# A change to a kernel

A Trainium2 kernel in Tile for eight cores. Each change is traced through the code before it is run; then its result is given, and at the end why.

## The inputs

From the reference program:

~~~python
D_MODEL = 1024
BATCH = 1
SEQ = 256
DEPTH = 2
GRID_W = 64
RET_HEADS = 4
RET_DK = 128
RET_DV = 256
NA_HEADS = 16
NA_DH = 64
NA_WIN_ROWS = 8
NA_WIN_COLS = 16
ML_HEADS = 4
ML_DK = 128
ML_DV = 256
ML_CONV_W = 5
CHUNK = 128
D_FF = -(-8 * D_MODEL // (3 * 256)) * 256
ROPE_BASE = 10000.0
EPS = 1e-6
N_BRANCH = 3
RET_QK = RET_HEADS * RET_DK
RET_V = RET_HEADS * RET_DV
NA_W = NA_HEADS * NA_DH
ML_QK = ML_HEADS * ML_DK
ML_V = ML_HEADS * ML_DV
IN_SPLITS = (RET_QK, RET_QK, RET_V, RET_V, NA_W, NA_W, NA_W, ML_QK, ML_QK, ML_V, ML_V, 4 * ML_HEADS, N_BRANCH * D_MODEL)
IN_W = sum(IN_SPLITS)
kernel_name = "hybrid_retention_natten_mlstm_encoder"
_drawn_inputs = setup_float32
def setup_float32(seed: int = 0) -> dict:
    key = jax.random.key(0)
    ks = jax.random.split(key, 24)
    f32 = jnp.float32
    def nrm(k, shape, scale):
        return jax.random.normal(k, shape, f32) * scale
    x = nrm(ks[0], (BATCH, SEQ, D_MODEL), 1.0)
    norm1_g = 1.0 + nrm(ks[1], (DEPTH, D_MODEL), 0.02)
    w_in = nrm(ks[2], (DEPTH, D_MODEL, IN_W), D_MODEL ** -0.5)
    gate_b = nrm(ks[3], (DEPTH, N_BRANCH * D_MODEL), 0.02)
    ret_base = jnp.log(2.0 ** (5.0 + jnp.arange(RET_HEADS, dtype=f32)) - 1.0)
    ret_decay_logit = ret_base[None, None, :] + nrm(ks[4], (DEPTH, 2, RET_HEADS), 0.1)
    na_rpb = nrm(ks[5], (DEPTH, NA_HEADS, 2 * NA_WIN_ROWS - 1, 2 * NA_WIN_COLS - 1), 0.02)
    ml_conv_w = nrm(ks[6], (DEPTH, ML_CONV_W, 2 * ML_QK), ML_CONV_W ** -0.5)
    ml_conv_b = nrm(ks[7], (DEPTH, 2 * ML_QK), 0.02)
    i_bias = nrm(ks[8], (DEPTH, 2, 1, ML_HEADS), 0.1)
    f_bias = jnp.linspace(3.0, 6.0, ML_HEADS, dtype=f32)[None, None, None, :] + nrm(ks[9], (DEPTH, 2, 1, ML_HEADS), 0.1)
    ml_gate_b = jnp.concatenate([i_bias, f_bias], axis=2)
    ml_norm_g = 1.0 + nrm(ks[10], (DEPTH, ML_V), 0.02)
    w_ret_o = nrm(ks[11], (DEPTH, RET_V, D_MODEL), RET_V ** -0.5)
    w_na_o = nrm(ks[12], (DEPTH, NA_W, D_MODEL), NA_W ** -0.5)
    w_ml_o = nrm(ks[13], (DEPTH, ML_V, D_MODEL), ML_V ** -0.5)
    w_out = nrm(ks[14], (DEPTH, D_MODEL, D_MODEL), D_MODEL ** -0.5)
    norm2_g = 1.0 + nrm(ks[15], (DEPTH, D_MODEL), 0.02)
    w_ffn_up = nrm(ks[16], (DEPTH, D_MODEL, 2 * D_FF), D_MODEL ** -0.5)
    w_ffn_down = nrm(ks[17], (DEPTH, D_FF, D_MODEL), D_FF ** -0.5)
    final_g = 1.0 + nrm(ks[18], (D_MODEL,), 0.02)
    return {"x": x, "norm1_g": norm1_g, "w_in": w_in, "gate_b": gate_b, "ret_decay_logit": ret_decay_logit,
            "na_rpb": na_rpb, "ml_conv_w": ml_conv_w, "ml_conv_b": ml_conv_b, "ml_gate_b": ml_gate_b,
            "ml_norm_g": ml_norm_g, "w_ret_o": w_ret_o, "w_na_o": w_na_o, "w_ml_o": w_ml_o, "w_out": w_out,
            "norm2_g": norm2_g, "w_ffn_up": w_ffn_up, "w_ffn_down": w_ffn_down, "final_g": final_g}
def setup_float32(seed=0):
    import zlib
    import numpy as np
    out = dict(_drawn_inputs(seed))
    spreads = {}
    factors = {'gate_b': 8.0,
     'na_rpb': 35.311,
     'ml_conv_b': 7.303,
     'ml_norm_g': 6.225,
     'norm2_g': 2.674,
     'final_g': 8.469}
    for name, (base, spread) in spreads.items():
        noise = np.random.default_rng([zlib.crc32(name.encode()), seed]).standard_normal(out[name].shape)
        drawn = base * np.exp(spread * noise) if base else spread * noise
        out[name] = __import__('jax').numpy.asarray(drawn.astype(out[name].dtype))
    for name, factor in factors.items():
        out[name] = (out[name] * factor).astype(out[name].dtype)
    return out
def setup_inputs():
    return {k: jnp.asarray(v).astype(jnp.bfloat16) for k, v in setup_float32(0).items()}
~~~

## The kernel

This version passes the check below. Parts that the changes do not touch are left out, as marked.

~~~python
import numpy as np
import ml_dtypes
import concourse.bass as bass
from concourse import mybir
BF = mybir.dt.bfloat16
F32 = mybir.dt.float32
ACT = mybir.ActivationFunctionType
ALU = mybir.AluOpType
AX = mybir.AxisListType
CORES = ("core_a", "core_b", "hbm")
DEPTH, T, D = 2, 256, 1024
FF = 352
EPS = 1e-6
BIG = 1.0e30
NF = 24
def input_shard_spec():
    return {
        "na_rpb": (None, CORES, None, None),
        "w_ret_o": (None, None, CORES),
        "w_na_o": (None, None, CORES),
        "w_ml_o": (None, None, CORES),
        "w_out": (None, None, CORES),
        "w_ffn_down": (None, CORES, None),
        "norm2_g": (None, CORES),
        "final_g": (CORES,),
    }
# ... lines 27 to 74 left out
def kernel(tc, ins, outs):
# ... lines 76 to 83 left out
    def order(later, earlier):
        tc.add_manual_dep(later.ins, earlier.ins.name,
                          mybir.DependencyInfo(mybir.DependencyClass.NoSync, mybir.DependencyReason.DATA), reason="order")
    from contextlib import ExitStack
    with ExitStack() as es:
# ... lines 89 to 93 left out
        s1 = es.enter_context(tc.sbuf_pool(name="work1", bufs=1))
        pm = es.enter_context(tc.psum_pool(name="pm", bufs=4))
        pa = es.enter_context(tc.psum_pool(name="pa", bufs=4))
        def mmt(shape, dt=F32, name="mm"):
            return pm.tile(shape, dt, name=name, tag="mm")
        def att(shape, dt=F32, name="at"):
            return pa.tile(shape, dt, name=name, tag="at")
        IB = cp.tile([128, 128], BF, name="IBT")
        d_id = nc.inline_tensor(np.eye(128, dtype=np.float32).astype(ml_dtypes.bfloat16), name="ident")
        nc.sync.dma_start(out=IB[:], in_=d_id[:, :])
        IB = IB[:]
        XTOK = cp.tile([128, 2, D], BF, name="XTOK")
# ... lines 106 to 108 left out
        VN1 = cp.tile([8, 128], BF, name="VN1")
# ... lines 110 to 113 left out
        PCF = cp.tile([128, NF], F32, name="PCF")
        PCB = cp.tile([128, 2048], BF, name="PCB")
        VR = cp.tile([35, 128], BF, name="VR")
        GBR = cp.tile([128, 48], BF, name="GBR")
# ... lines 118 to 126 left out
        JB, RB = PCB[:, 128:256], PCB[:, 256:384]
        WIN, WNEG = PCB[:, 384:448], PCB[:, 448:512]
        MKF, MKB = PCB[:, 512:640], PCB[:, 640:768]
        CA = PCB[:, 1024:1536].rearrange("p (a t) -> p a t", a=2)
        CS = PCB[:, 1536:2048].rearrange("p (a t) -> p a t", a=2)
        CF = cp.tile([128, 4, 128], F32, name="CF")
        nc.vector.memset(CF[:, 3, :], -1.0)
        IF, NU, NL, NO = (CF[:, i, :] for i in range(4))
        isml, isret, hml, hret = (PCF[:, i:i + 1] for i in range(4))
        hmlq = PCF[:, 16:17]
        ONE = cp.tile([128, 1], BF, name="ONE")
        nc.vector.memset(ONE[:], 1.0)
        LF = cp.tile([128, 2, 4], F32, name="LF")
        nc.vector.memset(LF[:], 0.0)
        FOUR = cp.tile([128, 1], BF, name="FOUR")
        nc.vector.memset(FOUR[:], 4.0)
        ONEF = cp.tile([1, 1], F32, name="ONEF")
        nc.vector.memset(ONEF[:], 1.0)
        NEGC = cp.tile([128, 1], F32, name="NEGC")
        nc.vector.memset(NEGC[:], -3.0e38)
        MH = cp.tile([128, 2], F32, name="MH")
        nc.vector.memset(MH[:], -0.5)
        WZ = cp.tile([128, 512], BF, name="WZ")
        nc.vector.memset(WZ[:], 0.0)
        GFB = cp.tile([128, 128], BF, name="GFB")
        GFF = cp.tile([128, 128], F32, name="GFF")
        PADQ = [ap_.tile([128, 2, T + 4], BF, name=f"PADQ{l}") for l in range(2)]
        for l in range(2):
            nc.vector.memset(PADQ[l][:], 0.0)
        W = []
        pend = []
        def feed(n, after=None):
            for _ in range(n):
                if not pend:
                    return
                for d in pend.pop(0)():
                    if after is not None:
                        tc.add_manual_dep(d.ins, after.ins.name, mybir.DependencyInfo(mybir.DependencyClass.Sync, mybir.DependencyReason.DATA), reason="throttle")
        for l in range(DEPTH):
# ... lines 166 to 168 left out
            def cols(off, n, wl=wl):
                return lambda: wl[:, :, bass.ds(off, n)]
            for name, shape in (("t1", [128, 8, 400]), ("qk", [128, 8, 256]), ("nqk", [128, 8, 256]), ("nb", [128, 2, 6, 64]),
# ... lines 172 to 174 left out
                w[name] = wp.tile(shape, BF, name=f"{name}{l}")
            def add(*parts):
                pend.append(lambda: [nc.sync.dma_start(out=dst, in_=src() if callable(src) else src) for dst, src in parts])
            add((w["t1"][:, :, 384:400], cols(9216, 16)))
            if l == 0:
                feed(1)
                nc.sync.dma_start(out=PCB[:], in_=d_pcb[:, :, :].rearrange("c p f -> p c f")[:, bass.ds(pid, 1), :].rearrange("p c f -> p (c f)"))
                XOT = cp.tile([128, 2, 128], BF, name="XOT")
# ... lines 183 to 209 left out
        EVX = ep.tile([128, 8, T], BF, name="EVX")
        EVX2 = ep.tile([128, 8, T], BF, name="EVX2")
        EVNA = ep.tile([128, 8, T], BF, name="EVNA")
        EVRM = [ep.tile([128, 8, 2, 128], BF, name=f"EVRM{i}") for i in range(2)]
        EVM = [ep.tile([128, 8, 128], BF, name=f"EVM{i}") for i in range(2)]
        EVD = [ep.tile([128, 8, 128], BF, name=f"EVD{i}") for i in range(2)]
        EVS2 = [ep.tile([128, 8], F32, name=f"EVS2{i}") for i in range(2)]
        EVS1 = [ep.tile([128, 8], F32, name=f"EVS1{i}") for i in range(2)]
        XT0 = ep.tile([128, 8, T], BF, name="XT0")
        RSC = ap_.tile([128, 2], F32, name="RSC")
        RSB = ap_.tile([128, T], F32, name="RSB")
        RSH2 = ap_.tile([128, 2], F32, name="RSH2")
        RQ2 = ap_.tile([128, 2], F32, name="RQ2")
        VG1 = cp.tile([128, 8], F32, name="VG1")
        VC = cp.tile([128, 35], F32, name="VC")
        SS = cp.tile([128, 2], F32, name="SS")
        GB4 = cp.tile([128, 2, 2, 2], F32, name="GB4")
        gt = cp.tile([128, 8, 4], F32, name="gt")
        gt2 = cp.tile([128, 4, 4], F32, name="gt2")
        gr2 = cp.tile([128, 4], F32, name="gr2")
        VT = cp.tile([128, 24], F32, name="VT")
        VTB = cp.tile([128, 20], BF, name="VTB")
        VH = cp.tile([128, 10], F32, name="VH")
        xo = ap_.tile([128, T], F32, name="xo")
        EPC = cp.tile([128, 2], F32, name="EPC")
        nc.vector.memset(EPC[:, 0:1], D * EPS / 8)
        nc.vector.memset(EPC[:, 1:2], 4 * D * EPS / 8)
        def rpow(dst, src):
            nc.gpsimd.tensor_tensor(out=dst, in0=src, in1=MH[:, 0:dst.shape[1]], op=ALU.pow)
        def stats_reduce(ev):
            s = sp.tile([128, 1], F32, name="ssum")
            nc.vector.tensor_reduce(out=s[:], in_=ev[:], axis=AX.X, op=ALU.add)
            return s[:]
        def build_dg(l, q, eng):
            if q == 0:
                W[l]["dg"] = wp.tile([128, 10, 128], BF, name=f"DG{l}")
            eng.tensor_tensor(out=W[l]["dg"][:, q * 5:q * 5 + 5, :], in0=IB.unsqueeze(1).to_broadcast([128, 5, 128]),
                              in1=VTB[:, q * 10 + l * 5:q * 10 + l * 5 + 5].unsqueeze(2).to_broadcast([128, 5, 128]), op=ALU.mult)
        def build_nb(l):
            eng = nc.gpsimd
            nbv = W[l]["nb"][:].rearrange("p h r c -> p (h r) c")
            eng.tensor_tensor(out=nbv, in0=nbv, in1=WNEG.unsqueeze(1).to_broadcast([128, 12, 64]), op=ALU.add)
        def build_ng(l):
            nc.gpsimd.tensor_scalar(out=W[l]["ng"][:], in0=W[l]["ng"][:], scalar1=hml, scalar2=None, op0=ALU.mult)
        def build_w4(l):
            W4 = s1.tile([128, 8, 4], BF, name="W4")
            w4t = s1.tile([128, 8, 4, 4], BF, name="w4t")
            nc.vector.tensor_tensor(out=w4t[:], in0=W[l]["t1"][:, :, 384:400].rearrange("p k (a h) -> p k a h", h=4),
                                    in1=PCF[:, 8:12].unsqueeze(1).unsqueeze(1).to_broadcast([128, 8, 4, 4]), op=ALU.mult)
            with nc.allow_low_precision("one-hot select"):
                nc.vector.tensor_reduce(out=W4[:], in_=w4t[:], axis=AX.X, op=ALU.add)
            W[l]["w4"] = W4
        def warm(n):
            ps = att([128, 512], F32, "warm")
            for _ in range(n):
                nc.tensor.matmul(ps[:], WZ[:, 0:128], WZ[:], start=True, stop=True)
        def table(name, after=None):
            pre = nc.scalar.preload_act_table_set(name)
            if after is not None:
                order(pre, after)
            return pre
# ... lines 271 to 273 left out
        junk = s1.tile([128, D], BF, name="junk", tag="P4")
# ... lines 275 to 302 left out
        nc.vector.tensor_tensor(out=g41, in0=g41, in1=gr2[:].unsqueeze(2), op=ALU.add)
        def setup_conv():
            vps = att([128, 24], BF, "vps")
            nc.tensor.transpose(vps[:], VR[0:24, :], IB[0:24, 0:24])
            nc.vector.tensor_scalar(out=VT[:], in0=vps[:], scalar1=isml, scalar2=None, op0=ALU.mult)
            ctr = VT[:, 0:20].rearrange("p (a k) -> p a k", k=5)[:, :, 2:3]
            nc.vector.tensor_scalar(out=ctr, in0=ctr, scalar1=isret, scalar2=None, op0=ALU.add)
            nc.vector.tensor_copy(VTB[:], VT[:, 0:20])
            build_dg(0, 0, nc.vector)
            build_dg(0, 1, nc.gpsimd)
            nc.vector.tensor_scalar(out=VH[:, 0:4], in0=VT[:, 20:24], scalar1=0.5, scalar2=None, op0=ALU.mult)
        def setup_rest():
            vps = att([128, 35], BF, "vps")
            nc.tensor.transpose(vps[:], VR[:], IB[0:35, 0:35])
            nc.vector.tensor_scalar(out=VH[:, 4:10], in0=vps[:, 24:30], scalar1=0.5, scalar2=None, op0=ALU.mult)
            nc.vector.tensor_scalar(out=VC[:, 30:35], in0=vps[:, 30:35], scalar1=32.0, scalar2=None, op0=ALU.mult)
            xps = att([128, T], BF, "xps")
            for b in range(2):
                nc.tensor.transpose(xps[:, b * 128:(b + 1) * 128], XOT[:, b, :], IB)
            nc.scalar.copy(xo[:], xps[:])
        last_act = None
        outs_sh = [EVNA[:], EVX2[:], EVX[:]] + [t[:] for t in EVRM + EVM + EVD + EVS2 + EVS1]
        with tc.collective(replica_groups=[list(range(8))], shared_outs=outs_sh, sems=30) as cc:
            for l in range(DEPTH):
                w = W[l]
                last = l == DEPTH - 1
                XT = EVX if last else XT0
                sem = list(cc.sems)[l * 15:l * 15 + 15]
                def bcast(dst, src, si, pat="R p f -> S p R f", kind="repeat"):
                    inc = cc.remote_dma_broadcast_einops(dst, src, remote_sem=sem[si], **{kind: pat})
                    cc.wait_inc(sem[si], inc, acquire=[dst])
                RSH = s1.tile([128, 2], F32, name="RSH")
                RSR = s1.tile([128, 2], F32, name="RSR")
                VN = s1.tile([128, 2, 384], BF, name="VN")
                G4 = s1.tile([128, 2, 4], F32, name="G4")
                nab = s1.tile([128, 2, 2], F32, name="nab")
                lg = s1.tile([128, 2, 2], F32, name="lg")
                MB_ = s1.tile([128, 2, T], F32, name="MB_")
                AC_ = s1.tile([128, 2, 2], F32, name="AC_")
                ARD = s1.tile([128, 4, 128], F32, name="ARD")
                WW = s1.tile([128, 6, 128], BF, name="WW")
                BC_ = s1.tile([128, 2, 2], F32, name="BC_")
                EM = s1.tile([128, 2, 2], F32, name="EM")
                U1 = s1.tile([128, 2, T], BF, name="U1")
                TH = s1.tile([128, 2, T], BF, name="TH")
                QK = s1.tile([128, 2, T], BF, name="QK")
                M2 = s1.tile([128, 2, T], BF, name="M2")
                NQK = s1.tile([128, 3, T], BF, name="NQK")
                RSBM = s1.tile([128, 2, T], F32, name="RSBM")
                P4 = s1.tile([128, 2, 2, T], BF, name="P4", tag="P4")
                SM = s1.tile([128, 2, 2], F32, name="SM")
                MXN = s1.tile([128, 2, 2], F32, name="MXN")
                RI = s1.tile([128, 2, 2], F32, name="RI")
                PT = s1.tile([128, 2, 2, T], BF, name="PT")
                YNA = s1.tile([128, T], BF, name="YNA")
                GS = s1.tile([128, 2, T], BF, name="GS")
                SW = s1.tile([128, 6, 128], BF, name="SW")
                DN = s1.tile([128, 4], F32, name="DN")
                mv = s1.tile([128, 2, 2], F32, name="mv")
                rv = s1.tile([128, 2], F32, name="rv")
                THM = s1.tile([128, 3, T], BF, name="THM")
                QKP = PADQ[l]
                P = {}
                def proj_t(wt, c0, ps):
                    for k in range(8):
                        nc.tensor.matmul(ps, wt[:, k, c0:c0 + 128], XT[:, k, :], start=(k == 0), stop=(k == 7))
                def gates(b):
                    if b == 0:
                        P["gp"] = att([128, 2, 4], F32, "gp")
                    for k in range(8):
                        nc.tensor.matmul(P["gp"][:, b, :], XT[:, k, b * 128:(b + 1) * 128], w["w4"][:, k, :],
                                         start=(k == 0), stop=(k == 7))
                def t1(b, k0=0, k1=8):
                    if k0 == 0:
                        P["t1", b] = mmt([128, 384], F32, "t1")
                    ps = P["t1", b]
                    for k in range(k0, k1):
                        nc.tensor.matmul(ps[:], XT[:, k, b * 128:(b + 1) * 128], w["t1"][:, k, 0:384],
                                         start=(k == 0), stop=(k == 7))
                def vn(b):
                    if b:
                        nc.scalar.mul(VN[:, b, :], P["t1", b][:], RSC[:, b:b + 1])
                    else:
                        nc.vector.tensor_scalar(out=VN[:, b, :], in0=P["t1", b][:], scalar1=RSC[:, b:b + 1], scalar2=None, op0=ALU.mult)
                def stats(b):
                    rpow(RSC[:, b:b + 1], stats_reduce(EVS1[b]))
                def rsb_mm():
                    ps = P["rsb"] = att([128, T], F32, "rsps")
                    for b in range(2):
                        nc.tensor.matmul(ps[:, b * 128:(b + 1) * 128], RSC[:, b:b + 1].to_broadcast([128, 128]), IF, start=True, stop=True)
                def rsb_ev():
                    nc.vector.tensor_copy(RSB[:], P["rsb"][:])
                def small():
                    nc.gpsimd.tensor_scalar(out=RSH[:], in0=RSC[:], scalar1=0.5, scalar2=None, op0=ALU.mult)
                    nc.gpsimd.tensor_scalar(out=RSR[:], in0=RSC[:], scalar1=hret, scalar2=None, op0=ALU.mult)
                def g4(b):
                    nc.vector.scalar_tensor_tensor(out=G4[:, b, :], in0=P["gp"][:, b, :], scalar=RSC[:, b:b + 1],
                                                   in1=GB4[:, l].rearrange("p a b -> p (a b)"), op0=ALU.mult, op1=ALU.add)
                def lf():
                    xg = G4[:].rearrange("p b (d t) -> p b d t", t=2)[:, :, :, 1]
                    nc.vector.scalar_tensor_tensor(out=nab[:], in0=xg, scalar=-1.0, in1=xg, op0=ALU.mult, op1=ALU.min)
                    nc.scalar.activation(lg[:], nab[:], ACT.Exp)
                    e2 = nc.scalar.activation(lg[:], lg[:], ACT.Ln, bias=1.0)
                    table("exp_and_others", e2)
                    nc.vector.scalar_tensor_tensor(out=LF[:, :, 0:2].rearrange("p d b -> p b d"), in0=xg, scalar=0.0, in1=lg[:], op0=ALU.min, op1=ALU.subtract)
                def qk(i):
                    if i == 0:
                        P["qk"] = mmt([128, 2, T], F32, "qk")
                    proj_t(w["qk"], i * 128, P["qk"][:, i, :])
                def qkp():
                    nc.vector.tensor_tensor(out=QKP[:, :, 2:2 + T], in0=P["qk"][:], in1=RSB[:].unsqueeze(1).to_broadcast([128, 2, T]), op=ALU.mult)
                def arow():
                    bcp = att([128, 2, 2], F32, "bcp")
                    bcf = bcp[:].rearrange("p a b -> p (a b)")
                    lff = LF[:].rearrange("p a b -> p (a b)")
                    nc.tensor.matmul(bcf, NU, lff[:, 0:4], start=True, stop=False)
                    nc.tensor.matmul(bcf[:, 2:4], NL, lff[:, 4:6], start=False, stop=False)
                    nc.tensor.matmul(bcf[:, 1:3], NO, lff[:, 0:6:5], start=False, stop=True)
                    nc.vector.tensor_tensor(out=AC_[:], in0=bcp[:], in1=G4[:].rearrange("p b (d t) -> p t d b", t=2)[:, 0], op=ALU.add)
                def arow2():
                    ps = P["arow"] = att([128, 2, T], F32, "arow")
                    for d in range(2):
                        for b in range(2):
                            nc.tensor.matmul(ps[:, d, b * 128:(b + 1) * 128], AC_[:, d, b:b + 1].to_broadcast([128, 128]), IF, start=True, stop=True)
                def scan(d):
                    if d == 0:
                        nc.vector.tensor_tensor_scan(out=MB_[:, 0, :], data0=NEGC[:].to_broadcast([128, T]), data1=P["arow"][:, 0, :], initial=-3.0e38, op0=ALU.max, op1=ALU.max)
                    else:
                        P["scan"] = nc.vector.tensor_tensor_scan(out=MB_[:, 1, ::-1], data0=NEGC[:].to_broadcast([128, T]), data1=P["arow"][:, 1, ::-1], initial=-3.0e38, op0=ALU.max, op1=ALU.max)
                def ard():
                    nc.scalar.activation(WW[:, 4, :], MB_[:, 0, 128:256], ACT.Exp, bias=AC_[:, 0, 0:1], scale=-1.0)
                    nc.scalar.activation(WW[:, 5, :], MB_[:, 1, 0:128], ACT.Exp, bias=AC_[:, 1, 1:2], scale=-1.0)
                    for d in range(2):
                        for b in range(2):
                            nc.vector.scalar_tensor_tensor(out=ARD[:, d * 2 + b, :], in0=MB_[:, d, b * 128:(b + 1) * 128],
                                                           scalar=AC_[:, d, b:b + 1], in1=MKF if d == 0 else MKB, op0=ALU.subtract, op1=ALU.max)
                def wwx():
                    nc.scalar.activation(WW[:, 0:4, :], ARD[:], ACT.Exp, scale=-1.0)
                def mcp():
                    ps = P["mcp"] = att([128, 2, 2], F32, "mcp")
                    for d in range(2):
                        for b in range(2):
                            nc.tensor.matmul(ps[:, d, b:b + 1], MB_[0:1, d, b * 128:(b + 1) * 128], ONEF[:], start=True, stop=True)
                def emx():
                    nc.vector.tensor_tensor(out=BC_[:], in0=AC_[:], in1=G4[:].rearrange("p b (d t) -> p t d b", t=2)[:, 0], op=ALU.subtract)
                    nc.vector.tensor_tensor(out=BC_[:], in0=BC_[:], in1=P["mcp"][:], op=ALU.subtract)
                    nc.scalar.activation(EM[:], BC_[:], ACT.Exp)
                def conv():
                    u1 = P["u1"] = mmt([128, 2, T], F32, "u1")
                    for i in range(2):
                        for k in range(5):
                            nc.tensor.matmul(u1[:, i, :], w["dg"][:, i * 5 + k, :], QKP[:, i, k:k + T], start=(k == 0), stop=(k == 4))
                    u2 = P["u2"] = mmt([128, 2, T], F32, "u2")
                    nc.tensor.matmul(u2[:], RB, QKP[:, :, 2:2 + T], start=True, stop=True)
                def th():
                    for i in range(2):
                        ci = l * 2 + i
                        nc.scalar.activation(TH[:, i, :], P["u1"][:, i, :], ACT.Tanh, bias=VH[:, ci:ci + 1], scale=0.5)
                    for i in range(2):
                        ci = l * 2 + i
                        nc.scalar.activation(U1[:, i, :], P["u1"][:, i, :], ACT.Identity, bias=VT[:, 20 + ci:21 + ci])
                def qkx():
                    nc.vector.tensor_tensor(out=M2[:], in0=P["u2"][:], in1=CS, op=ALU.mult)
                    for i in range(2):
                        nc.vector.scalar_tensor_tensor(out=TH[:, i, :], in0=TH[:, i, :], scalar=hmlq if i == 0 else hml, in1=CA[:, i, :], op0=ALU.mult, op1=ALU.add)
                    nc.vector.tensor_tensor(out=TH[:], in0=TH[:], in1=U1[:], op=ALU.mult)
                    nc.vector.tensor_tensor(out=QK[:], in0=TH[:], in1=M2[:], op=ALU.add)
                def stm():
                    st = P["st"] = att([128, 2, T], F32, "st")
                    for jb in range(2):
                        nc.tensor.matmul(st[:, jb, :], QK[:, 1, jb * 128:(jb + 1) * 128], QK[:, 0, :], start=True, stop=True)
                def nqk():
                    ps = P["nqk"] = mmt([128, 2, T], F32, "nqk")
                    for i in range(2):
                        proj_t(w["nqk"], i * 128, ps[:, i, :])
                def rsbm():
                    for h in range(2):
                        nc.scalar.mul(RSBM[:, h, :], P["rsb"][:], PCF[:, 17 + h:18 + h])
                def nqke():
                    nc.vector.tensor_tensor(out=NQK[:, 0:2, :], in0=P["nqk"][:, 0, :].unsqueeze(1).to_broadcast([128, 2, T]), in1=RSBM[:], op=ALU.mult)
                    nc.vector.tensor_tensor(out=NQK[:, 2, :], in0=P["nqk"][:, 1, :], in1=RSB[:], op=ALU.mult)
                def score(h):
                    ps = P["S", h] = att([128, 2, T], F32, "S")
                    for qb in range(2):
                        nc.tensor.matmul(ps[:, qb, :], NQK[:, h, qb * 128:(qb + 1) * 128], NQK[:, 2, :], start=True, stop=False)
                        nc.tensor.matmul(ps[:, qb, :], JB, w["nb"][:, h, 2 - 2 * qb:6 - 2 * qb, :].rearrange("p r c -> p (r c)"),
                                         start=False, stop=True)
                def smax(h):
                    ps = P["S", h]
                    P["mx"] = nc.vector.tensor_reduce(out=MXN[:, h, :], in_=ps[:], axis=AX.X, op=ALU.max, negate=True)
                    for qb in range(2):
                        nc.scalar.activation(P4[:, h, qb, :], ps[:, qb, :], ACT.Exp, bias=MXN[:, h, qb:qb + 1],
                                             accum_out=SM[:, h, qb:qb + 1])
                def sdiv(h):
                    nc.vector.reciprocal(RI[:, h, :], SM[:, h, :])
                    for qb in range(2):
                        nc.vector.tensor_scalar(out=P4[:, h, qb, :], in0=P4[:, h, qb, :], scalar1=RI[:, h, qb:qb + 1],
                                                scalar2=None, op0=ALU.mult)
                def ptr(h):
                    pt = att([128, 2, T], BF, "pt")
                    for kb in range(2):
                        for qb in range(2):
                            nc.tensor.transpose(pt[:, kb, qb * 128:(qb + 1) * 128], P4[:, h, qb, kb * 128:(kb + 1) * 128], IB)
                    if h:
                        nc.vector.tensor_copy(PT[:, h], pt[:])
                    else:
                        nc.scalar.copy(PT[:, h], pt[:])
                def pvm(h):
                    if h == 0:
                        P["pv"] = att([128, T], F32, "pv")
                    for kb in range(2):
                        nc.tensor.matmul(P["pv"][h * 64:(h + 1) * 64, :], VN[:, kb, 256 + h * 64:256 + (h + 1) * 64],
                                         PT[:, h, kb, :], start=(kb == 0), stop=(kb == 1))
                def yna_c():
                    P["yna"] = nc.scalar.copy(YNA[:], P["pv"][:])
                def yna_b():
                    bcast(EVNA[:], YNA[:], 0)
                def gproj(b):
                    ps = P["g", b] = mmt([128, T], F32, "gp")
                    for k in range(8):
                        nc.tensor.matmul(ps[:], XT[:, k, b * 128:(b + 1) * 128], w["g"][:, k, :], start=(k == 0), stop=(k == 7))
                def gate(b):
                    ps = P["g", b]
                    tg = sp.tile([128, T], BF, name="tg")
                    nc.scalar.activation(tg[:], ps[:], ACT.Tanh, scale=RSH[:, b:b + 1])
                    gg = sp.tile([128, T], BF, name="gg")
                    nc.vector.scalar_tensor_tensor(out=gg[:], in0=ps[:], scalar=RSR[:, b:b + 1], in1=w["ng"][:], op0=ALU.mult, op1=ALU.add)
                    nc.vector.scalar_tensor_tensor(out=GS[:, b, :], in0=tg[:], scalar=1.0, in1=gg[:], op0=ALU.add, op1=ALU.mult)
                def swx():
                    st = P["st"]
                    std = bass.AP(st[:].tensor, st[:].offset, [list(st[:].ap[0]), [384, 2], [1, 128]])
                    nc.vector.tensor_tensor(out=SW[:, 4:6, :], in0=st[:].rearrange("p a (b c) -> p (a b) c", c=128)[:, 1:3, :], in1=WW[:, 4:6, :], op=ALU.mult)
                    for d in range(2):
                        nc.vector.tensor_tensor(out=SW[:, d * 2:d * 2 + 2, :], in0=std, in1=WW[:, d * 2:d * 2 + 2, :], op=ALU.mult)
                TERMS = {(0, 0): [(0, 0)], (0, 1): [(0, 4), (1, 1)], (1, 0): [(0, 2), (1, 5)], (1, 1): [(1, 3)]}
                def denm():
                    den = P["den"] = att([128, 4], F32, "den")
                    for ib in range(2):
                        for d in range(2):
                            tt = TERMS[(d, ib)]
                            for n_, (jb, o) in enumerate(tt):
                                nc.tensor.matmul(den[:, d * 2 + ib:d * 2 + ib + 1], SW[:, o, :], ONE[:], start=(n_ == 0), stop=(n_ == len(tt) - 1))
                def numm(ib):
                    nm = P["num", ib] = mmt([128, 2, T], F32, "num")
                    for d in range(2):
                        tt = TERMS[(d, ib)]
                        for n_, (jb, o) in enumerate(tt):
                            nc.tensor.matmul(nm[:, d, :], SW[:, o, :], VN[:, jb, 0:256], start=(n_ == 0), stop=(n_ == len(tt) - 1))
                def dnx():
                    den = P["den"]
                    nc.vector.scalar_tensor_tensor(out=DN[:], in0=den[:], scalar=-1.0, in1=EM[:].rearrange("p a b -> p (a b)"), op0=ALU.mult, op1=ALU.max)
                    nc.vector.tensor_tensor(out=DN[:], in0=den[:], in1=DN[:], op=ALU.max)
                    nc.vector.reciprocal(DN[:], DN[:])
                    nc.vector.tensor_scalar(out=DN[:], in0=DN[:], scalar1=isml, scalar2=isret, op0=ALU.mult, op1=ALU.add)
                def hha(ib):
                    hh = P["hh", ib] = sp.tile([128, T], F32, name="hh")
                    nc.scalar.mul(hh[:], P["num", ib][:, 0, :], DN[:, ib:ib + 1])
                def hhx(ib):
                    nm, hh = P["num", ib], P["hh", ib]
                    nc.vector.scalar_tensor_tensor(out=hh[:], in0=nm[:, 1, :], scalar=DN[:, 2 + ib:3 + ib], in1=hh[:],
                                                   op0=ALU.mult, op1=ALU.add)
                    bs = sp.tile([128, 6], F32, name="bs")
                    nc.vector.bn_stats(out=bs[:], in_=hh[:])
                    nc.vector.bn_aggr(out=mv[:, ib, :], in_=bs[:])
                def rvx(ib):
                    nc.gpsimd.tensor_scalar(out=rv[:, ib:ib + 1], in0=mv[:, ib, 1:2], scalar1=EPS, scalar2=None, op0=ALU.add)
                    nc.gpsimd.tensor_tensor(out=rv[:, ib:ib + 1], in0=rv[:, ib:ib + 1], in1=MH[:, 0:1], op=ALU.pow)
                    dg = P["dgr", ib] = sp.tile([128, 128], BF, name="dgr")
                    nc.gpsimd.tensor_scalar(out=dg[:], in0=IB, scalar1=rv[:, ib:ib + 1], scalar2=None, op0=ALU.mult)
                def lnx(ib):
                    hn = P["hn", ib] = sp.tile([128, T], BF, name="hn")
                    nc.vector.scalar_tensor_tensor(out=hn[:], in0=P["hh", ib][:], scalar=mv[:, ib, 0:1], in1=GS[:, ib, :], op0=ALU.subtract, op1=ALU.mult)
                def lny(ib):
                    yp = att([128, 2, 128], F32, "yp")
                    for s in range(2):
                        nc.tensor.matmul(yp[:, s, :], P["hn", ib][:].rearrange("p (c s) -> p s c", s=2)[:, s, :], P["dgr", ib][:], start=True, stop=True)
                    YT = sp.tile([128, 2, 128], BF, name="YT")
                    P["yt"] = nc.scalar.copy(YT[:], yp[:])
                    bcast(EVRM[ib][:].rearrange("p r s t -> p r (s t)"), YT[:].rearrange("p s t -> p (s t)"), 1 + ib)
                def mixm(b):
                    ps = P["mix", b] = mmt([128, T], F32, "mix")
                    proj_t(w["mix"], b * 128, ps[:])
                def mixe(b):
                    ms = sp.tile([128, T], BF, name="ms")
                    nc.vector.tensor_tensor(out=ms[:], in0=P["mix", b][:], in1=RSB[:], op=ALU.mult)
                    ci = 4 + l * 3 + b
                    nc.scalar.activation(THM[:, b, :], ms[:], ACT.Tanh, bias=VH[:, ci:ci + 1], scale=0.5)
                if not last:
                    gates(0)
                    gates(1)
                    nc.gpsimd.tensor_copy(CF[:, 1:3, :], PCB[:, 768:1024].rearrange("p (a b) -> p a b", a=2))
                    rsb_mm()
                    g4(0)
                    g4(1)
                    lf()
                    rsb_ev()
                    small()
                    gq.dma_start(out=VR[24:30, :], in_=ins["gate_b"].rearrange("l (b c) -> (l b) c", b=3)[:, bass.ds(pid * 128, 128)])
                    gq.dma_start(out=VR[30:32, :], in_=ins["norm1_g"][:, bass.ds(pid * 128, 128)])
                    gq.dma_start(out=VR[32:34, :], in_=ins["norm2_g"][:, :])
                    gq.dma_start(out=VR[34:35, :], in_=ins["final_g"].rearrange("(a c) -> a c", a=1))
                    gq.dma_start(out=GFB[:], in_=ins["final_g"][:].partition_broadcast(128))
                    warm(3)
                    arow()
                    qk(0)
                    setup_conv()
                    arow2()
                    rsbm()
                    qk(1)
                else:
                    table("natural_log_exp_and_others", last_act)
                    stats(0)
                    gates(0)
                    g4(0)
                    stats(1)
                    gates(1)
                    qk(0)
                    g4(1)
                    lf()
                    rsb_mm()
                    rsb_ev()
                    small()
                    arow()
                    qk(1)
                    rsbm()
                    qkp()
                    arow2()
                scan(0)
                scan(1)
                if last:
                    feed(10, P["scan"])
                else:
                    qkp()
                conv()
                mcp()
                ard()
                nqk()
                build_nb(l)
                build_ng(l)
                if last:
                    nc.gpsimd.tensor_scalar(out=GFF[:], in0=GFB[:], scalar1=32.0, scalar2=None, op0=ALU.mult)
                th()
                wwx()
                qkx()
                nqke()
                emx()
                t1(0, 0, 3)
                stm()
                t1(0, 3, 6)
                score(0)
                score(1)
                t1(0, 6, 8)
                t1(1)
                swx()
                smax(0)
                smax(1)
                vn(0)
                vn(1)
                sdiv(0)
                denm()
                numm(0)
                numm(1)
                dnx()
                sdiv(1)
                hha(0)
                hha(1)
                ptr(0)
                hhx(0)
                ptr(1)
                hhx(1)
                gproj(0)
                pvm(0)
                pvm(1)
                yna_c()
                yna_b()
                rvx(0)
                rvx(1)
                if not last:
                    setup_rest()
                if not last:
                    feed(2, P["yna"])
                gproj(1)
                gate(0)
                lnx(0)
                mixm(0)
                gate(1)
                lny(0)
                lnx(1)
                mixm(1)
                lny(1)
                mixm(2)
                if not last:
                    feed(2, P["yt"])
                mixe(0)
# ... lines 697 to 704 left out
                for hf in range(2):
# ... lines 706 to 711 left out
                    zz = sp.tile([128, 3, 128], BF, name="zz")
                    nc.vector.scalar_tensor_tensor(out=zz[:], in0=THM[:, :, hf * 128:(hf + 1) * 128], scalar=1.0, in1=z[:], op0=ALU.add, op1=ALU.mult)
                    mg = sp.tile([128, 128], BF, name="mg")
                    nc.vector.tensor_tensor(out=mg[:], in0=zz[:, 0, :], in1=zz[:, 1, :], op=ALU.add)
                    mgi = nc.vector.tensor_tensor(out=mg[:], in0=mg[:], in1=zz[:, 2, :], op=ALU.add)
                    bcast(EVM[hf][:], mg[:], 3 + hf)
                warm(7)
                def push_q(hf):
                    tsl = slice(hf * 128, hf * 128 + 128)
                    sq = P["sq", hf] = sp.tile([128, 128], BF, name="sq")
                    nc.scalar.activation(sq[:], xo[:, tsl], ACT.Square)
                def push_s(hf, dsts, ssi, ec):
                    sq = P["sq", hf]
                    sps = att([128, 1], F32, "sps")
                    nc.tensor.matmul(sps[:], sq[:], (FOUR if ec else ONE)[:], start=True, stop=True)
                    sv = sp.tile([128, 1], F32, name="sv")
                    nc.scalar.activation(sv[:], sps[:], ACT.Identity, bias=EPC[:, ec:ec + 1])
                    bcast(dsts[:].unsqueeze(2), sv[:], ssi)
                def push_x(hf, gcol, dst, si):
                    tsl = slice(hf * 128, hf * 128 + 128)
                    xg_ = sp.tile([128, 128], BF, name="xgm")
                    P["xg"] = nc.vector.tensor_scalar(out=xg_[:], in0=xo[:, tsl], scalar1=gcol, scalar2=None, op0=ALU.mult)
                    bcast(dst, xg_[:], si)
                    push_q(hf)
# ... lines 736 to 746 left out
                A = {}
                def fstats(hf):
                    rpow(RSH2[:, hf:hf + 1], stats_reduce(EVS2[hf]))
                    nc.gpsimd.tensor_tensor(out=RQ2[:, hf:hf + 1], in0=RSH2[:, hf:hf + 1], in1=RSH2[:, hf:hf + 1], op=ALU.mult)
                def fup(hf, au):
                    ps = A[hf, au] = mmt([128, FF], F32, "up")
                    for k in range(8):
                        nc.tensor.matmul(ps[:], EVX2[:, k, hf * 128:(hf + 1) * 128], w["up"][:, k, au * FF:(au + 1) * FF], start=(k == 0), stop=(k == 7))
                def fa(hf):
                    ta = A[hf, "ta"] = sp.tile([128, FF], BF, name="ta")
                    ti = nc.scalar.activation(ta[:], A[hf, 0][:], ACT.Tanh, scale=RSH2[:, hf:hf + 1])
                    nc.vector.scalar_tensor_tensor(out=ta[:], in0=ta[:], scalar=1.0, in1=A[hf, 0][:], op0=ALU.add, op1=ALU.mult)
                    return ti
                def fu(hf):
                    ac = A[hf, "ac"] = sp.tile([128, FF], BF, name="ac")
                    nc.vector.scalar_tensor_tensor(out=ac[:], in0=A[hf, 1][:], scalar=RQ2[:, hf:hf + 1], in1=A[hf, "ta"][:], op0=ALU.mult, op1=ALU.mult)
                def ft(hf):
                    ac = A[hf, "ac"]
                    at3 = att([128, 3, 128], BF, "at3")
                    for m in range(3):
                        n = 128 if m < 2 else 96
                        nc.tensor.transpose(at3[0:n, m, :], ac[:, m * 128:m * 128 + n], IB)
                    act = A[hf, "act"] = sp.tile([128, 3, 128], BF, name="act")
                    nc.vector.tensor_copy(act[:, 0:2, :], at3[:, 0:2, :])
                    nc.scalar.copy(act[0:96, 2, :], at3[0:96, 2, :])
                def fdown(hf, s4):
                    act = A[hf, "act"]
                    if s4 == 0:
                        A[hf, "DM"] = sp.tile([128, 8, 128], BF, name="DM")
                    DM = A[hf, "DM"]
# ... lines 777 to 790 left out
                fu(0)
                if not last:
                    build_dg(1, 0, nc.gpsimd)
                fstats(1)
                if not last:
                    build_dg(1, 1, nc.gpsimd)
                    build_w4(1)
                fup(1, 0)
# ... lines 799 to 808 left out
                if last:
                    xkp = att([128, 2, 128], F32, "xkp")
                    for hf in range(2):
                        nc.tensor.matmul(xkp[:, hf, :], xo[:, hf * 128:(hf + 1) * 128], IF, start=True, stop=True)
                    XOK = s1.tile([128, 2, 128], F32, name="XOK")
                    nc.scalar.copy(XOK[:], xkp[:])
                else:
                    warm(4)
                for hf in range(2):
                    tsl = slice(hf * 128, hf * 128 + 128)
                    ps = mmt([128, 128], F32, "xs")
                    if not last:
                        for r in range(8):
                            nc.tensor.matmul(ps[:], EVD[hf][:, r, :], IB, start=(r == 0), stop=(r == 7))
                        nc.vector.scalar_tensor_tensor(out=xo[:, tsl], in0=ps[:], scalar=2.0, in1=xo[:, tsl], op0=ALU.mult, op1=ALU.add)
                        push_x(hf, VC[:, 31:32], EVX[:, :, tsl], 11 + hf)
                        push_s(hf, EVS1[hf], 13 + hf, 0)
                        warm(3 + 2 * hf)
                    else:
                        for r in range(8):
                            nc.tensor.matmul(ps[:], IB, EVD[hf][:, r, :], start=(r == 0), stop=(r == 7))
                        xk = sp.tile([128, 128], F32, name="xk")
                        nc.vector.scalar_tensor_tensor(out=xk[:], in0=ps[:], scalar=2.0, in1=XOK[:, hf, :], op0=ALU.mult, op1=ALU.add)
                        sqk = sp.tile([128, 128], BF, name="sqk")
                        sv = sp.tile([128, 1], F32, name="sv")
                        nc.scalar.activation(sqk[:], xk[:], ACT.Square, accum_out=sv[:])
                        xt = sp.tile([128, 128], BF, name="xt")
                        nc.vector.tensor_tensor(out=xt[:], in0=xk[:], in1=GFF[:], op=ALU.mult)
                        nc.vector.tensor_scalar(out=sv[:], in0=sv[:], scalar1=EPC[:, 0:1], scalar2=None, op0=ALU.add)
                        bcast(EVS1[hf][:].unsqueeze(2), sv[:], 13 + hf)
                        bcast(EVX[:, :, tsl], xt[:], 11 + hf)
                if not last:
                    feed(5, P["xg"])
                else:
                    for hf in range(2):
                        rpow(RSC[:, hf:hf + 1], stats_reduce(EVS1[hf]))
                    for hf in range(2):
                        ob = sp.tile([128, D], BF, name="ob")
                        nc.vector.tensor_scalar(out=ob[:].rearrange("p (r c) -> p r c", r=8), in0=EVX[:, :, hf * 128:(hf + 1) * 128], scalar1=RSC[:, hf:hf + 1], scalar2=None, op0=ALU.mult)
                        nc.sync.dma_start(out=out[0, hf * 128:(hf + 1) * 128, :], in_=ob[:])
~~~

## The check

Each version is built for the chip and then run in the instruction-level simulator with its race detector on. The run must end, and the outputs must be finite and agree with the reference within bounds. A version can fail by a data race, a semaphore race, a deadlock, NaN or inf, wrong values, a read of memory that it has not written, or a refusal by the build. The simulator fills memory that was never written with NaN and refuses most reads of bytes that still belong to an earlier tile. Tile gives a tile its slot at its first write; tiles of one tag take their slots in the order in which the code first writes them, while other ready work may be reordered; a deadlock over slots is found when the kernel is built.

## Change 1, to the kernel above

~~~diff
--- before.py
+++ after.py
@@ -353,7 +353,6 @@
                 SM = s1.tile([128, 2, 2], F32, name="SM")
                 MXN = s1.tile([128, 2, 2], F32, name="MXN")
                 RI = s1.tile([128, 2, 2], F32, name="RI")
-                PT = s1.tile([128, 2, 2, T], BF, name="PT")
                 YNA = s1.tile([128, T], BF, name="YNA")
                 GS = s1.tile([128, 2, T], BF, name="GS")
                 SW = s1.tile([128, 6, 128], BF, name="SW")
@@ -380,10 +379,7 @@
                         nc.tensor.matmul(ps[:], XT[:, k, b * 128:(b + 1) * 128], w["t1"][:, k, 0:384],
                                          start=(k == 0), stop=(k == 7))
                 def vn(b):
-                    if b:
-                        nc.scalar.mul(VN[:, b, :], P["t1", b][:], RSC[:, b:b + 1])
-                    else:
-                        nc.vector.tensor_scalar(out=VN[:, b, :], in0=P["t1", b][:], scalar1=RSC[:, b:b + 1], scalar2=None, op0=ALU.mult)
+                    nc.vector.tensor_scalar(out=VN[:, b, :], in0=P["t1", b][:], scalar1=RSC[:, b:b + 1], scalar2=None, op0=ALU.mult)
                 def stats(b):
                     rpow(RSC[:, b:b + 1], stats_reduce(EVS1[b]))
                 def rsb_mm():
@@ -439,13 +435,14 @@
                 def wwx():
                     nc.scalar.activation(WW[:, 0:4, :], ARD[:], ACT.Exp, scale=-1.0)
                 def mcp():
-                    ps = P["mcp"] = att([128, 2, 2], F32, "mcp")
-                    for d in range(2):
-                        for b in range(2):
-                            nc.tensor.matmul(ps[:, d, b:b + 1], MB_[0:1, d, b * 128:(b + 1) * 128], ONEF[:], start=True, stop=True)
+                    dgm = s1.tile([128, 4, 128], F32, name="dgm", tag="PTD")
+                    nc.gpsimd.tensor_tensor(out=dgm[:], in0=MB_[:].rearrange("p d (b i) -> p (d b) i", i=128),
+                                            in1=IF.unsqueeze(1).to_broadcast([128, 4, 128]), op=ALU.mult)
+                    P['dgm'] = dgm
                 def emx():
-                    nc.vector.tensor_tensor(out=BC_[:], in0=AC_[:], in1=G4[:].rearrange("p b (d t) -> p t d b", t=2)[:, 0], op=ALU.subtract)
-                    nc.vector.tensor_tensor(out=BC_[:], in0=BC_[:], in1=P["mcp"][:], op=ALU.subtract)
+                    nc.vector.tensor_reduce(out=BC_[:].rearrange("p d b -> p (d b)"), in_=P['dgm'][:], axis=AX.X, op=ALU.add)
+                    nc.gpsimd.tensor_tensor(out=BC_[:], in0=AC_[:], in1=BC_[:], op=ALU.subtract)
+                    nc.gpsimd.tensor_tensor(out=BC_[:], in0=BC_[:], in1=G4[:].rearrange("p b (d t) -> p t d b", t=2)[:, 0], op=ALU.subtract)
                     nc.scalar.activation(EM[:], BC_[:], ACT.Exp)
                 def conv():
                     u1 = P["u1"] = mmt([128, 2, T], F32, "u1")
@@ -499,20 +496,22 @@
                         nc.vector.tensor_scalar(out=P4[:, h, qb, :], in0=P4[:, h, qb, :], scalar1=RI[:, h, qb:qb + 1],
                                                 scalar2=None, op0=ALU.mult)
                 def ptr(h):
-                    pt = att([128, 2, T], BF, "pt")
+                    if h == 0:
+                        P["PT"] = s1.tile([128, 2, 2, T], BF, name="PT", tag="PTD")
+                    pt = P["pt", h] = att([128, 2, T], BF, "pt")
                     for kb in range(2):
                         for qb in range(2):
                             nc.tensor.transpose(pt[:, kb, qb * 128:(qb + 1) * 128], P4[:, h, qb, kb * 128:(kb + 1) * 128], IB)
-                    if h:
-                        nc.vector.tensor_copy(PT[:, h], pt[:])
-                    else:
-                        nc.scalar.copy(PT[:, h], pt[:])
+                    if h == 0:
+                        nc.scalar.copy(P["PT"][:, h], pt[:])
+                def ptc(h):
+                    nc.vector.tensor_copy(P["PT"][:, h], P["pt", h][:])
                 def pvm(h):
                     if h == 0:
                         P["pv"] = att([128, T], F32, "pv")
                     for kb in range(2):
                         nc.tensor.matmul(P["pv"][h * 64:(h + 1) * 64, :], VN[:, kb, 256 + h * 64:256 + (h + 1) * 64],
-                                         PT[:, h, kb, :], start=(kb == 0), stop=(kb == 1))
+                                         P["PT"][:, h, kb, :], start=(kb == 0), stop=(kb == 1))
                 def yna_c():
                     P["yna"] = nc.scalar.copy(YNA[:], P["pv"][:])
                 def yna_b():
@@ -527,7 +526,9 @@
                     nc.scalar.activation(tg[:], ps[:], ACT.Tanh, scale=RSH[:, b:b + 1])
                     gg = sp.tile([128, T], BF, name="gg")
                     nc.vector.scalar_tensor_tensor(out=gg[:], in0=ps[:], scalar=RSR[:, b:b + 1], in1=w["ng"][:], op0=ALU.mult, op1=ALU.add)
-                    nc.vector.scalar_tensor_tensor(out=GS[:, b, :], in0=tg[:], scalar=1.0, in1=gg[:], op0=ALU.add, op1=ALU.mult)
+                    P["tg", b], P["gg", b] = tg, gg
+                def gsx(b):
+                    nc.vector.scalar_tensor_tensor(out=GS[:, b, :], in0=P["tg", b][:], scalar=1.0, in1=P["gg", b][:], op0=ALU.add, op1=ALU.mult)
                 def swx():
                     st = P["st"]
                     std = bass.AP(st[:].tensor, st[:].offset, [list(st[:].ap[0]), [384, 2], [1, 128]])
@@ -591,6 +592,7 @@
                     gates(0)
                     gates(1)
                     nc.gpsimd.tensor_copy(CF[:, 1:3, :], PCB[:, 768:1024].rearrange("p (a b) -> p a b", a=2))
+                    setup_conv()
                     rsb_mm()
                     g4(0)
                     g4(1)
@@ -605,14 +607,15 @@
                     warm(3)
                     arow()
                     qk(0)
-                    setup_conv()
+                    qk(1)
+                    rsbm()
+                    qkp()
                     arow2()
-                    rsbm()
-                    qk(1)
                 else:
                     table("natural_log_exp_and_others", last_act)
                     stats(0)
                     gates(0)
+                    warm(2)
                     g4(0)
                     stats(1)
                     gates(1)
@@ -631,13 +634,11 @@
                 scan(1)
                 if last:
                     feed(10, P["scan"])
-                else:
-                    qkp()
                 conv()
-                mcp()
                 ard()
                 nqk()
                 build_nb(l)
+                mcp()
                 build_ng(l)
                 if last:
                     nc.gpsimd.tensor_scalar(out=GFF[:], in0=GFB[:], scalar1=32.0, scalar2=None, op0=ALU.mult)
@@ -651,41 +652,43 @@
                 t1(0, 3, 6)
                 score(0)
                 score(1)
+                swx()
+                denm()
                 t1(0, 6, 8)
                 t1(1)
-                swx()
                 smax(0)
                 smax(1)
+                dnx()
                 vn(0)
+                sdiv(0)
                 vn(1)
-                sdiv(0)
-                denm()
+                gproj(0)
                 numm(0)
                 numm(1)
-                dnx()
                 sdiv(1)
+                gate(0)
+                gsx(0)
                 hha(0)
                 hha(1)
                 ptr(0)
+                ptr(1)
                 hhx(0)
-                ptr(1)
+                rvx(0)
+                ptc(1)
                 hhx(1)
-                gproj(0)
                 pvm(0)
                 pvm(1)
+                gproj(1)
                 yna_c()
                 yna_b()
-                rvx(0)
                 rvx(1)
                 if not last:
                     setup_rest()
-                if not last:
                     feed(2, P["yna"])
-                gproj(1)
-                gate(0)
                 lnx(0)
+                gate(1)
+                gsx(1)
                 mixm(0)
-                gate(1)
                 lny(0)
                 lnx(1)
                 mixm(1)
@@ -823,7 +826,7 @@
                         nc.vector.scalar_tensor_tensor(out=xo[:, tsl], in0=ps[:], scalar=2.0, in1=xo[:, tsl], op0=ALU.mult, op1=ALU.add)
                         push_x(hf, VC[:, 31:32], EVX[:, :, tsl], 11 + hf)
                         push_s(hf, EVS1[hf], 13 + hf, 0)
-                        warm(3 + 2 * hf)
+                        warm(3 + hf)
                     else:
                         for r in range(8):
                             nc.tensor.matmul(ps[:], IB, EVD[hf][:, r, :], start=(r == 0), stop=(r == 7))
~~~

### Trace

1. The hunks, in the diff's order.
 - `PT` loses its own tag in s1.
 - `vn` uses VectorE for both b.
 - `mcp` no longer makes a PSUM "mcp" tile. It writes SBUF `dgm`, [128,4,128] F32, tag "PTD", on GpSimd. `emx` reduces `dgm` on VectorE and subtracts twice on GpSimd.
 - `ptr` creates `P["PT"]` under tag "PTD" and copies only h=0. The new `ptc` copies h=1. `pvm` reads `P["PT"]`.
 - `gate` is split into `gate` and `gsx`.
 - Layer 0: `setup_conv` moves up, ahead of `rsb_mm`. `qk(1)`, `rsbm`, `qkp` now come before `arow2`.
 - Layer 1 gains `warm(2)`, an extra "at" tile.
 - `mcp` moves behind `build_nb`.
 - `swx`, `denm`, `dnx`, `gproj`, `gate`, `rvx` move earlier, which alters the sequence of "mm" and "at" tiles.
 - The last `warm` is shortened.

2. Does the diagonal give what the matmul gave? Before, `ps[i,d,b]` was `MB_[0, d, b*128+i]` times 1. Now `dgm[p,(d b),i] = MB_[p,d,b*128+i]*IF[p,i]`, and the sum over i leaves `MB_[p,d,b*128+p]`. Equality requires all partitions of `MB_` to hold the same row. `arow2` multiplies `AC_[:, d, b:b+1].to_broadcast([128,128])` as lhsT by `IF`, so output[m,n] = AC[n] for every m. The scans then run alike on each partition, and the values match. That `IF` is an identity follows from its use in `rsb_mm`; the lines that load it are left out, but earlier reads need it too.

3. Could 0 times something give NaN? `MB_` is a running max of finite `AC_` from an initial -3.0e38, and its first element is already max(-3e38, AC). The products are finite, and the off-diagonal ones are zeros.

4. Sign and layout in `emx`: old BC = AC − G4 − m, new BC = AC − m − G4. `dgm`'s middle index is (d b), and the output `BC_` as "p (d b)" agrees. `G4` as "p t d b"[:,0] is the view the old line used. The reduction is F32 to F32, so low-precision accumulation does not arise.

5. Operand legality. GpSimd now reads `MB_`, `IF`, `AC_`, `BC_`, `G4`. All are cp or s1 tiles in SBUF; `mcp` and `emx` touch no PSUM, which GpSimd cannot reach. `rearrange("p d (b i) -> p (d b) i")` has d stride 256 and b stride 128, so it merges. All operands start at partition 0. Does GpSimd reading its own previous output cross cores? Each partition reads only itself, so the warning about Q7 cores in the Trainium skill's GPSIMD page does not bite.

6. Tag "PTD" with one slot: `dgm` is 4*128*4 = 2048 bytes and PT is 2*2*256*2 = 2048 bytes, so s1 does not grow. Write order is dgm(0), PT(0), dgm(1), PT(1). PT(0)'s first write is the ScalarE copy in `ptr(0)`, which needs `dgm`'s only reader, the reduce in `emx`. That reduce is earlier in VectorE order and waits only on `mcp`. `dgm`(1) needs `pvm(1)` of layer 0, long past. Is any reader of `dgm` placed after PT's first write? `emx` is the only one and precedes `ptr`, so no cycle forms.

7. PT contents before `pvm`: `ptr(0)` fills [:,0] on ScalarE, and `ptc(1)` fills [:,1] from `P["pt",1]`, made in `ptr(1)`. The calls run ptr(0), ptr(1), hhx(0), rvx(0), ptc(1), hhx(1), pvm(0), pvm(1). Both halves are written first.

8. "at" slots, four. Layer 0: gp, vps, rsps, warm, bcp, arow, st, S0, S1, den, pt0, pt1, pv.
 - vps sits beside gp. It is read by `setup_conv`'s VectorE lines, which do not depend on `g4`.
 - rsps lives to `rsbm`, now ahead of `arow2`.
 - warm has no reader. bcp ends at `AC_`, and arow ends at the scans.
 - At den: st, S0, S1 live, den fourth. den's first write waits for `swx`, which needs `st`, `WW` and nothing behind den.
 - pt0 takes st's slot (free after `swx`). pt1 needs S0 and pv needs S1 or den, freed by `smax` and `dnx`, which precede them on VectorE and ScalarE.
 
 Layer 1 has gp, warm, rsps, bcp, arow: gp ends at `g4(1)`, and the added warm frees once its matmuls end. No circular wait appears.

9. "mm" slots, four: qk, u1, u2, nqk, t1_0, t1_1, g0, num0, num1, g1, mix0, mix1, mix2.
 - t1_0 takes qk's slot after `qkp`. t1_1, g0 and num0 take those of u1, u2, nqk, ended by `th`, `qkx`, `nqke`.
 - num1 needs t1_0 (`vn(0)`), and g1 needs t1_1 (`vn(1)`).
 - mix0 needs g0, last read in `gate(0)`, which comes after `sdiv(1)` and does not wait for any mix.
 - mix1 and mix2 need num0 and num1, ended by `hhx`.
 
 This chain always moves forward.

10. In-order queues: PE now has `denm` ahead of `t1(0,6,8)`. It waits on VectorE `swx`, behind `emx`'s reduce, behind GpSimd `mcp`, behind `build_nb` (a weight load) and the scans. None needs a later PE instruction. `swx` also needs ScalarE `wwx`, which needs `ard`, already earlier on VectorE. No ring closes.

11. Accumulation groups: den's four columns share a bank, each group closed before the next `start=True`, and a clear drops bits, not data. The t1_0 group stays open across `stm`, `score`, `denm`, but those have other tiles and so other banks. g0 is whole before num0.

12. `setup_conv` early: does `VR[0:24]` have a writer before it? Between its new and old places the only VR writes are rows 24:30, 30:32, 32:34 and 34:35, all printed, so rows 0:24 were already filled by left-out earlier lines. `VR[:]` in full is read only in `setup_rest`, still after those DMAs. `IB`, `isml` and `isret` are set earlier likewise. `build_dg(0,0)` still precedes `build_dg(0,1)`.

13. `qkp` before `arow2` in layer 0: it reads P["qk"], complete after `qk(1)`, and `RSB` from `rsb_ev`, both above it. Layer 1 already has the write at that point.

14. Weights: `gproj(1)`, `gate(0)` and `gsx(0)` now precede `feed(2, P["yna"])`. Could that feed bring `g` or `ng`? `gproj(0)` preceded it before the change and read the same `w["g"]`, and `build_ng` rewrites `w["ng"]` earlier still. `mixm` remains behind the feed.

15. `gate`/`gsx`: tg and gg for b are consumed by `gsx(b)` before the other b is made, so one of each is live as before. GS[:,0] precedes `lnx(0)`, and GS[:,1] from `gsx(1)` precedes `lnx(1)`. RSH and RSR come from `small()`.

16. `rvx(0)` after `hhx(0)`: mv[:,0] is written there. dgr still has two live tiles, as it did. The sp buffer count is left out, but no tag gains a live tile. `dnx` follows `denm` and `emx`, and `hha` reads DN afterwards.

17. Remote traffic: the broadcasts keep their order and `si` numbers. `P["yna"]` is set before its feed. `vn` on VectorE takes one PSUM input with a pointer scalar, which is legal. `warm` counts affect no data.

18. Weighing: the riskiest new access is the shared PTD slot, where PT overwrites `dgm`. It is closed by `emx`'s `tensor_reduce` being the only reader and coming before `ptr(0)`. No fault was found in arithmetic, slots or order. What remains is the left-out sp pool and table lines. The forecast is that the version passes.

Verdict before the run: it passes the check (chance of passing: 89 in 100).

### Result

The version passed the check.

## Why change 1 passed

A near version read memory that it had not written, or went out of bounds:

~~~text
concourse.bass_interp.WorkerFailure: Worker process crashed during simulation: 1 (exit code 1), 2 (exit code 1), 3 (exit code 1), 4 (exit code 1), 5 (exit code 1), 6 (exit code 1), 7 (exit code 1), 8 (exit code 1)
Worker 1 raised RuntimeError: Attempt to read data for sbuf tensor SW_340 (id: 109) accessed memory that's uninitialized
(The other workers' errors are in this exception's `raised`, and on stderr.)
~~~

From that version to this one:

~~~diff
--- before.py
+++ after.py
@@ -653,8 +653,8 @@
                 score(0)
                 score(1)
+                swx()
                 denm()
                 t1(0, 6, 8)
                 t1(1)
-                swx()
                 smax(0)
                 smax(1)
~~~

The place easiest to break is the read of `SW`. The change pulls `denm()` up from behind `sdiv(0)` to a place ahead of `t1(0, 6, 8)`, and its matmuls take `SW[:, o, :]` for o = 0, 4, 1, 2, 5, 3, so all six slots. Only `swx()` writes them: `SW[:, 4:6, :]` once and `SW[:, d * 2:d * 2 + 2, :]` for d = 0 and 1. Tile derives a dependency from the order in which the code issues accesses, so the writer must be called first.

In the near version `denm()` stood before `swx()`. Its message, a read of `SW_340` that is "uninitialized", fits that: the matmuls had no earlier writer to wait for. The deciding rule comes from the code and this message. Here `swx()` precedes `denm()`, and its own inputs exist by then: `st` from `stm()`, `WW[:, 4:6, :]` from `ard()`, `WW[:, 0:4, :]` from `wwx()`. `numm` reads `SW` later still.

The other new sharing, `dgm` and `PT` under "PTD", holds because the reduce in `emx()` is the only reader of `dgm` and is called before `ptr(0)`.

On a chip. No chip run of this version is shown, and a pass in the simulator leaves that open.

The trace in hindsight. The forecast was right. Step 10 came nearest to the deciding place: it has `denm` wait on "VectorE `swx`". But it treats the pair only as a queue question. No step asks who fills `SW[:, 0:6, :]` before the moved matmuls read it, and step 18 names the "PTD" slot as the riskiest access instead. That slot is sound, and steps 6 and 7 close it with the right lines. The recounts agree: 2048 bytes for each "PTD" tile, four "mm" and four "at" slots with forward chains. Steps 2, 12 and 16 rested partly on left-out lines (the load of `IF`, the first rows of `VR`, the `sp` pool); the pass settles those doubts for the simulator.

To carry over. To carry over: when a consumer such as `denm()` is moved up in a Tile kernel, check that the call that writes its tile moved up ahead of it: a read issued before its only writer gets no dependency on that writer and can find bytes that are unwritten or still belong to an earlier tile.
